# A change to a kernel

A Trainium2 kernel in raw Bass. Each change is traced through the code before it is run; then its result is given, and at the end why.

## The inputs

From the reference program:

~~~python
D_MODEL = 1024
BATCH = 1
SEQ = 512
DEPTH = 2
N_MIXERS = 2
N_Q_HEADS = 16
N_KV_HEADS = 2
HEAD_DIM = 64
QKV_DIM = (N_Q_HEADS + 2 * N_KV_HEADS) * HEAD_DIM
WINDOW = 128
ATTN_BLOCK = 128
N_REL_BUCKETS = 32
REL_MAX_DISTANCE = 128
CONV_DIM = D_MODEL
CONV_WIDTH = 3
N_GROUPS = 4
EXPERTS_PER_GROUP = 8
N_EXPERTS = N_GROUPS * EXPERTS_PER_GROUP
TOP_K_IN_GROUP = 2
EXPERT_FF = 512
MOE_BLOCK = 128
RMS_EPS = 1e-5
N_ATTN_LAYERS = (DEPTH + 1) // 2
N_CONV_LAYERS = DEPTH // 2
kernel_name = "hybrid_swa_shortconv_hmoe"
_drawn_inputs = setup_inputs
def setup_inputs(seed: int = 0) -> dict:
    key = jax.random.key(seed)
    ks = jax.random.split(key, 24)
    f32 = jnp.float32
    nrm = lambda k, shape, s: (jax.random.normal(k, shape, f32) * s)
    D = D_MODEL
    return {
        "x": nrm(ks[0], (BATCH, SEQ, D), 1.0),
        "norm_mix": 1.0 + nrm(ks[1], (DEPTH, D), 0.02),
        "norm_ffn": 1.0 + nrm(ks[2], (DEPTH, D), 0.02),
        "final_norm": 1.0 + nrm(ks[3], (D,), 0.02),
        "rel_bias": nrm(ks[4], (N_REL_BUCKETS, N_Q_HEADS), 0.5),
        "attn_w_qkv": nrm(ks[5], (N_ATTN_LAYERS, D, QKV_DIM), D ** -0.5),
        "attn_b_qkv": nrm(ks[6], (N_ATTN_LAYERS, QKV_DIM), 0.02),
        "attn_w_o": nrm(ks[7], (N_ATTN_LAYERS, N_Q_HEADS * HEAD_DIM, D), (N_Q_HEADS * HEAD_DIM) ** -0.5),
        "attn_b_o": nrm(ks[8], (N_ATTN_LAYERS, D), 0.02),
        "attn_sinks": nrm(ks[9], (N_ATTN_LAYERS, N_Q_HEADS), 1.0),
        "conv_w_in": nrm(ks[10], (N_CONV_LAYERS, D, 3 * CONV_DIM), D ** -0.5),
        "conv_w": nrm(ks[11], (N_CONV_LAYERS, CONV_WIDTH, CONV_DIM), CONV_WIDTH ** -0.5),
        "conv_w_out": nrm(ks[12], (N_CONV_LAYERS, CONV_DIM, D), CONV_DIM ** -0.5),
        "moe_w_group": nrm(ks[13], (DEPTH, D, N_GROUPS), D ** -0.5),
        "moe_b_group": nrm(ks[14], (DEPTH, N_GROUPS), 0.01),
        "moe_w_expert": nrm(ks[15], (DEPTH, D, N_EXPERTS), D ** -0.5),
        "moe_b_expert": nrm(ks[16], (DEPTH, N_EXPERTS), 0.01),
        "moe_w_gate_up": nrm(ks[17], (DEPTH, N_EXPERTS, D, 2 * EXPERT_FF), D ** -0.5),
        "moe_w_down": nrm(ks[18], (DEPTH, N_EXPERTS, EXPERT_FF, D), EXPERT_FF ** -0.5),
    }
def setup_inputs(seed=0):
    import zlib
    import numpy as np
    out = dict(_drawn_inputs(seed))
    spreads = {}
    factors = {}
    for name, (base, spread) in spreads.items():
        noise = np.random.default_rng([zlib.crc32(name.encode()), seed]).standard_normal(out[name].shape)
        drawn = base * np.exp(spread * noise) if base else spread * noise
        out[name] = __import__('jax').numpy.asarray(drawn.astype(out[name].dtype))
    for name, factor in factors.items():
        out[name] = (out[name] * factor).astype(out[name].dtype)
    return out
~~~

## The kernel

This version passes the check below. Parts that the changes do not touch are left out, as marked.

~~~python
from contextlib import ExitStack
import concourse.bass as bass
from concourse import mybir
P = 128
F32R = mybir.dt.float32r
F32 = mybir.dt.float32
I32 = mybir.dt.int32
U32 = mybir.dt.uint32
ALU = mybir.AluOpType
ACT = mybir.ActivationFunctionType
X = mybir.AxisListType.X
BLOCK = 64
# ... lines 13 to 30 left out
def build_trunk(nc, x, norm_mix, norm_ffn, final_norm, rel_bias, w_qkv, b_qkv, w_o, b_o, sinks,
                w_in, conv_w, w_out, w_group, b_group, w_expert, b_expert, w_gate_up, w_down, out):
    _, T, D = x.shape
    TT, DT = T // P, D // P
    L, E = w_gate_up.shape[0], w_gate_up.shape[1]
    FF = w_down.shape[2]
    FT = FF // P
    NG = w_group.shape[2]
    EG = E // NG
    H = sinks.shape[1]
    HD = 64
    KV = (w_qkv.shape[2] - H * HD) // (2 * HD)
    HG = H // KV
    GP = 8
    NR = GP + E
    ROUNDS = T // BLOCK
    HALF = D // 2
# ... lines 48 to 52 left out
    with ExitStack() as ctx:
        def sb(name, shape, dt=F32):
            return ctx.enter_context(nc.sbuf_tensor(name, shape, dt))
        def sem(name):
            return ctx.enter_context(nc.semaphore(name))
# ... lines 58 to 63 left out
        with ExitStack() as first:
            plain = {k: first.enter_context(nc.sbuf_tensor(k, shape, F32)) for k, shape in shared.items()}
        rounded = {k: sb(k + "_parts", shape, F32R) for k, shape in shared.items()}
        big, small, xr, xt, arena = (plain[k] for k in shared)
        h = sb("h", [P, TT, D])
        gain = sb("gain", [P, D])
        ident = sb("ident", [P, P])
# ... lines 71 to 86 left out
        ps = [ctx.enter_context(nc.psum_tensor(f"ps{i}", [P, 512], F32)) for i in range(8)]
# ... lines 88 to 106 left out
        scores = cut(2, HG, 2 * P)
# ... lines 108 to 118 left out
        rden = cut(3, HG)
# ... lines 120 to 129 left out
        def parts(a):
            return bass.AP(tensor=rounded[a.tensor.name], offset=a.offset, ap=[list(x) for x in a.ap])
        xt_low = xr[:].rearrange("p t (d c) -> p d t c", c=P)
        spare = small[:].rearrange("p s a b -> p (s a b)")
# ... lines 134 to 149 left out
        x_high = cut(TT, D)
# ... lines 151 to 176 left out
        query_in = sem("query_in")
# ... lines 178 to 184 left out
        h_biased = sem("h_biased")
        values_ready = sem("values_ready")
        h_ready = sem("h_ready")
        squares = sem("squares")
# ... lines 189 to 194 stand in the diff
        keys_ready = sem("keys_ready")
        xt_even = sem("xt_even")
# ... lines 197 to 200 left out
        qk_ps = sem("qk_ps")
        qk_ready = sem("qk_ready")
        score_ps = sem("score_ps")
        score_ready = sem("score_ready")
# ... lines 205 to 207 left out
        pT_ps = sem("pT_ps")
        pT_ready = sem("pT_ready")
        o_ps = sem("o_ps")
        rden_ready = sem("rden_ready")
        scaled_dve = sem("scaled_dve")
        scaled_act = sem("scaled_act")
        wo_high = sem("wo_high")
        wo_split = sem("wo_split")
        values_ps = sem("values_ps")
        oT_high = sem("oT_high")
        oT_ready = sem("oT_ready")
        mix_ps = sem("mix_ps")
        mix_used = sem("mix_used")
        gates_ps = sem("gates_ps")
        c_ready = sem("c_ready")
        conv_ready = sem("conv_ready")
        logits_ps = sem("logits_ps")
# ... lines 225 to 229 left out
        x_high_ready = sem("x_high_ready")
# ... lines 231 to 233 left out
        class Stage:
            def __init__(self, tag):
# ... lines 236 to 239 left out
                self.gu_done = sem(f"gu_done_{tag}")
# ... lines 241 to 244 left out
                self.down_done = sem(f"down_done_{tag}")
                self.row_ready = [sem(f"row_ready{j}_{tag}") for j in range(2)]
                self.scattered = [sem(f"scattered{j}_{tag}") for j in range(2)]
        main = [Stage(f"m{l}") for l in range(L)]
# ... lines 249 to 251 left out
        QUARTERS = 4
        QC = D // QUARTERS
# ... lines 254 to 279 stand in the diff
            w = big[:, q % BIG_SLOTS].rearrange("p a b -> p (a b)")[:, 0:DT * 3 * QC].rearrange(
                "p (a n) -> p a n", n=QC)[:, :, j * P - q * QC:(j + 1) * P - q * QC]
            return w, spare[:, j % 2 * CONV_W:(j % 2 + 1) * CONV_W].rearrange("p (a n) -> p a n", n=P)
        def out_weights(k):
            at = 2 * CONV_W + k * D if k < 2 else (k - 2) * D
            return big[:, QUARTERS % BIG_SLOTS, k, :], spare[:, at:at + D]
        def out_weights_wait(eng, k):
            if k >= 2:
                eng.wait_ge(gates_ps, DT - 1 if k < 5 else DT)
        block = ctx.enter_context(nc.Block())
        @block.sync
        def _(sp):
            def load_experts_over(l):
                sp.wait_ge(route_ready, l + 1)
                most = sp.value_load(fullest[0:1, 0:1], min_val=0, max_val=T)
                with sp.If(most > BLOCK):
                    with sp.Fori(1, ROUNDS) as r:
                        with sp.If(most > r * BLOCK):
# ... lines 298 to 305 left out
                            sp.wait_ge(over[l].down_done, r * E)
# ... lines 307 to 310 left out
                    sp.nop()
                with sp.Else():
# ... lines 313 to 320 stand in the diff
                        if n < RING:
                            sp.wait_ge(*early_free[n])
                        else:
                            before, used = divmod(n - RING, PIECES)
                            if used < 4:
                                sp.wait_ge(main[l].gu_done, 4 * before + used + 1)
                            else:
                                sp.wait_ge(main[l].down_done, 2 * before + used - 4 + 1)
# ... lines 329 to 332 left out
                        sp.dma_start(ring[l][n % RING], w).then_inc(ring_in[n % RING], 16)
# ... lines 334 to 357 left out
            sp.dma_start(br[:, 0:NG], b_group[0:1, :].to_broadcast([P, NG])).then_inc(router_in[0], 16)
            sp.dma_start(br[:, GP:NR], b_expert[0:1, :].to_broadcast([P, E])).then_inc(router_in[0], 16)
            load_experts(0)
            load_experts_over(0)
            for q in range(QUARTERS):
                if q == 1:
                    load_rows(0)
# ... lines 365 to 371 stand in the diff
                    sp.dma_start(dst[:, :, g, :], w_in[0, :, g * D + q * QC:g * D + (q + 1) * QC]
                                 .rearrange("(k p) n -> p k n", p=P)).then_inc(conv_in[q % 2], 16)
            sp.wait_ge(gates_ps, (QUARTERS - BIG_SLOTS + 1) * QC // P)
            sp.dma_start(big[:, QUARTERS % BIG_SLOTS], w_out[0].rearrange("(k p) n -> p k n", p=P)).then_inc(w_out_in, 16)
# ... lines 376 to 378 left out
            for t in range(TT):
                sp.wait_ge(xr_ready, 4 * TT + t + 1)
                sp.dma_start(out[0, t * P:(t + 1) * P, :], xr[:, t, :]).then_inc(out_done, 16)
            sp.wait_ge(out_done, 16 * TT)
        @block.gpsimd
        def _(pool):
            nc.gpsimd.memset(eps[:], RMS_EPS).then_inc(eps_ready, 1)
            nc.gpsimd.memset(ident[:], 0.0).then_inc(pool_step, 1)
# ... lines 387 to 398 left out
            w, high = key_value_weights()
            pool.wait_ge(kv_in, 16)
            for v in range(2):
                cols = slice(v * KV * HD, (v + 1) * KV * HD)
                nc.gpsimd.tensor_copy(parts(high[:, :, cols]), w[:, :, cols]).then_inc(kv_high, 1)
# ... lines 404 to 417 stand in the diff
            def scatter(S, l, j, i):
                pool.wait_ge(S.row_ready[j], i + 1)
# ... lines 420 to 422 left out
                    in_=y_rows[:, j, :], in_offset=None,
                    bounds_check=2 * NONE - 1, oob_is_err=False).then_inc(S.scattered[j], 16)
# ... lines 425 to 430 stand in the diff
                        .then_inc(x_split, 1)
                with pool.Fori(0, PAIRS) as i:
# ... lines 433 to 454 left out
        def _(act):
            def load_gain(i):
                src = [norm_mix[0:1, :], norm_ffn[0:1, :], norm_mix[1:2, :], norm_ffn[1:2, :],
                       final_norm.rearrange("(a d) -> a d", a=1)][i]
                act.dma_start(gain[:], src.to_broadcast([P, D])).then_inc(gain_in, 16)
            def load_router(l):
                act.dma_start(wr[:, :, 0:NG], w_group[l].rearrange("(p k) n -> p k n", p=P)).then_inc(router_in[l], 16)
                act.dma_start(wr[:, :, GP:NR], w_expert[l].rearrange("(p k) n -> p k n", p=P)).then_inc(router_in[l], 16)
                act.dma_start(br[:, 0:NG], b_group[l:l + 1, :].to_broadcast([P, NG])).then_inc(router_in[l], 16)
                act.dma_start(br[:, GP:NR], b_expert[l:l + 1, :].to_broadcast([P, E])).then_inc(router_in[l], 16)
            def root(i, t):
# ... lines 466 to 472 stand in the diff
                                     accum_out=ss[:, t:t + 1]).then_inc(squares, 1)
                act.wait_ge(squares, TT * i + t + 1)
                if i > 0:
                    act.wait_ge(xr_ready, TT * (i - 1) + t + 1)
                nc.scalar.activation(rstd[:, t:t + 1], ss[:, t:t + 1], ACT.Sqrt,
                                     bias=eps[:], scale=1.0 / D).then_inc(root_ready, 1)
            def take_turned(i, t):
                if i in (0, 2):
                    if i == 2 and t == 0:
                        act.wait_ge(h_ready, 2)
                    for half in range(2):
                        act.wait_ge(xt_ps, 8 * i + 2 * t + half + 1)
                        nc.scalar.activation(parts(xt[:, 4 * half:4 * half + 4, t * P:(t + 1) * P]),
                                             ps[(2 * t + half) % 4][:].rearrange("p (a b) -> p a b", b=P), ACT.Copy)\
                            .then_inc(xt_high, 1)
                    return
# ... lines 489 to 495 stand in the diff
                        take_turned(i, t - 1)
                    root(i, t)
                    if t >= 1 and i in (0, 2):
                        take_turned(i, t - 1)
                if i < 4:
                    take_turned(i, TT - 1)
                    act.wait_ge(xr_ready, TT * (i + 1))
                if i in (0, 2):
                    load_gain(i + 1)
# ... lines 505 to 508 left out
            def split_high(w, high):
# ... lines 510 to 516 stand in the diff
            act.wait_ge(qk_ready, 1)
            nc.scalar.activation(keys[HD:P, 0, :], keys[0:HD, 0, :], ACT.Copy)
            nc.scalar.activation(keys[0:HD, 1, :], keys[HD:P, 1, :], ACT.Copy).then_inc(keys_ready, 1)
# ... lines 520 to 550 stand in the diff
                    att_exp(u + 1)
# ... lines 552 to 559 stand in the diff
                act.wait_ge(shift_ready, 2 * l + 2)
                nc.scalar.activation(rt[:, :, 20:21], rt[:, :, 20:21], ACT.Exp).then_inc(exp_ready, 1)
            def take_picked(S, i):
                act.wait_ge(S.gathered, i * 3 + 1)
                for half in range(2):
                    nc.scalar.activation(picked[:, half * HALF:(half + 1) * HALF], ps[half][:], ACT.Copy)\
# ... lines 566 to 588 left out
            def experts(l):
# ... lines 590 to 597 left out
                with act.If(most > BLOCK):
# ... lines 599 to 607 left out
                        act.nop()
# ... lines 609 to 615 stand in the diff
            def split_conv(j):
# ... lines 617 to 619 left out
                if j >= 2:
                    act.wait_ge(gates_ps, j - 1)
# ... lines 622 to 652 left out
        def _(pe):
            def turn_tile(i, t):
                pe.wait_ge(xr_ready, TT * i + t + 1)
                for half in range(2):
                    f = 2 * t + half
                    if f >= 4:
                        pe.wait_ge(xt_odd if half else xt_even, TT * i + (f - 4) // 2 + 1)
                    for a in range(4):
                        d = half * 4 + a
                        mm = nc.tensor.transpose(ps[f % 4][:, a * P:(a + 1) * P],
                                                 xr[:, t, d * P:(d + 1) * P], ident[:])
                    mm.then_inc(xt_ps, 1)
                if t == TT - 1:
                    pe.wait_ge(xt_even, TT * (i + 1))
                    pe.wait_ge(xt_odd, TT * (i + 1))
# ... lines 668 to 670 left out
            def split_product(bank, left, left_low, right, right_low, start, stop):
                for a, b in ((left, right), (left, right_low), (left_low, right)):
                    mm = nc.tensor.matmul(bank, parts(a), parts(b), start=start and a is left and b is right,
                                          stop=stop and a is left_low)
                return mm
# ... lines 676 to 682 left out
            w, high = key_value_weights()
            for v in range(2):
                pe.wait_ge(kv_split, v + 1)
                cols = slice(v * KV * HD, (v + 1) * KV * HD)
                for k in range(DT):
# ... lines 688 to 708 stand in the diff
                        pe.wait_ge(score_ready, 8 * (u - 1) + hh + 4)
                    j, half = (g * HG + hh) // 2, hh % 2
                    slot = half * 4 + hh // 2
                    bank, col = slot // 2, (slot % 2) * 2 * P
                    r0 = half * HD
                    mm = nc.tensor.matmul(ps[bank][:, col:col + hi * P],
                                          queries(n)[r0:r0 + HD, j, :],
                                          keys[r0:r0 + HD, g, (TT - 1 - n) * P:(TT - 1 - n + hi) * P],
# ... lines 717 to 740 stand in the diff
                last = 0 if n == 0 else 1
                for c in range(last + 1):
                    for half in range(2):
                        mm = nc.tensor.matmul(ps[6][half * HD:(half + 1) * HD, :],
                                              values[:, TT - 1 - n + c, g * HD:(g + 1) * HD],
# ... lines 746 to 760 stand in the diff
                    pe.wait_ge(router_in[l], 16 * (4 + (3 if l else 0)))
                pe.wait_ge(xt_even, TT * (2 * l + 1) + t + 1)
                pe.wait_ge(xt_odd, TT * (2 * l + 1) + t + 1)
                for d in range(DT):
                    mm = nc.tensor.matmul(ps[4][:, t * NR:(t + 1) * NR], xt[:, d, t * P:(t + 1) * P], wr[:, d, :],
                                          start=(d == 0), stop=(d == DT - 1))
                mm.then_inc(logits_ps, 1)
            def keep_busy(n):
                for _ in range(n):
                    nc.tensor.matmul(ps[5][:], ident[:], ident[:].unsqueeze(1).to_broadcast([P, 4, P]),
                                     start=True, stop=True)
            def project(first, i, product):
                for t in range(TT):
                    for ks in ([range(5), range(5, DT)] if t == 0 else [range(DT)]):
                        for half in range(2):
                            f = 2 * t + half
                            if f >= 2:
                                pe.wait_ge(mix_used, first + f - 1)
                            for k in ks:
                                mm = product(ps[6 + f % 2][:], t, half, k)
                            if k == DT - 1:
                                mm.then_inc(mix_ps, 1)
                            if t >= 1 and half == 0:
                                turn_tile(i, t - 1)
                    if t >= 1:
                        logits(i // 2, t - 1)
                keep_busy(3)
# ... lines 788 to 802 stand in the diff
                nc.tensor.matmul(ranks[:, 0:TT], upper[:], marks, start=True, stop=False)
                for t in range(TT - 1):
                    mm = nc.tensor.matmul(ranks[:, t + 1:TT], ones[:],
                                          marks[:, t:t + 1, :].to_broadcast([P, TT - 1 - t, E]),
                                          start=False, stop=(t == TT - 2))
                mm.then_inc(rank_ps, 1)
            def count(l):
                for t in range(TT):
                    mm = nc.tensor.matmul(ps[7][:, 0:E], ones[:], marks[:, t, :], start=(t == 0), stop=(t == TT - 1))
                mm.then_inc(rank_ps, 1)
            def pick(S, i):
                pe.wait_ge(S.selected, i + 1)
                for t in range(TT):
                    for x in (x_high, xr):
                        for half in range(2):
                            mm = nc.tensor.matmul(ps[half][:], parts(sel[:, t].rearrange("p j s -> p (j s)")),
# ... lines 819 to 821 left out
            def turn_picked(S, i):
# ... lines 823 to 825 left out
                for d in range(DT):
                    if d % 4 == 0:
                        pe.wait_ge(S.rows_taken, i * 4 + d // 4 + 1)
                    mm = nc.tensor.transpose(ps[d // 4][:, (d % 4) * P:(d % 4 + 1) * P],
# ... lines 830 to 917 left out
            for j in range(DT):
                w, high = conv_weights(j)
                pe.wait_ge(w_split, CONV_SPLIT + j + 1)
                if j >= 2:
                    pe.wait_ge(conv_ready, j - 1)
                for g in range(3):
                    for k in range(DT):
                        mm = split_product(ps[3 * (j % 2) + g][:], high[:, 3 * k + g, :], w[:, 3 * k + g, :],
                                           xt[:, k, :], xt_low[:, k], k == 0, k == DT - 1)
                mm.then_inc(gates_ps, 1)
            def conv_product(bank, t, half, k):
                if t == 0 and half == 0:
                    pe.wait_ge(w_split, CONV_SPLIT + DT + k + 1)
                w, high = out_weights(k)
                cols = slice(half * HALF, (half + 1) * HALF)
                rows = slice(t * P, (t + 1) * P)
# ... lines 934 to 940 stand in the diff
        def _(dve):
            steps = [0]
            V = nc.vector
            def step(ins):
                ins.then_inc(dve_step, 1)
                steps[0] += 1
                dve.wait_ge(dve_step, steps[0])
            def norm_tile(i, t):
                dve.wait_ge(root_ready, TT * i + t + 1)
                step(V.reciprocal(rstd[:, t:t + 1], rstd[:, t:t + 1]))
                if t == 0:
                    dve.wait_ge(gain_in, 16 * (i + 1))
                out, hs, gs = xr[:, t, :], h[:, t, :], gain[:]
                if i in (1, 3):
                    out = out.rearrange("q (k p) -> q p k", p=P)
                    hs, gs = (a.rearrange("q (p k) -> q p k", p=P) for a in (hs, gs))
                V.scalar_tensor_tensor(out=out, in0=hs, scalar=rstd[:, t:t + 1],
                                       in1=gs, op0=ALU.mult, op1=ALU.mult).then_inc(xr_ready, 1)
            def take_turned(i, t):
                if i in (0, 2):
                    for half in range(2):
                        dve.wait_ge(xt_high, TT * i + 2 * t + half + 1)
                        ds = slice(4 * half, 4 * half + 4)
                        V.tensor_tensor(parts(xt_low[:, ds, t]), ps[(2 * t + half) % 4][:].rearrange(
                            "p (a b) -> p a b", b=P), parts(xt[:, ds, t * P:(t + 1) * P]), ALU.subtract)\
                            .then_inc(xt_odd if half else xt_even, 1)
                    return
                dve.wait_ge(xt_ps, 8 * i + 2 * t + 2)
                V.tensor_copy(xt[:, 4:8, t * P:(t + 1) * P],
                              ps[(2 * t + 1) % 4][:].rearrange("p (a b) -> p a b", b=P)).then_inc(xt_odd, 1)
            def norm(i, produce, ahead=False):
                if ahead:
                    produce(0)
                for t in range(TT):
                    if not ahead:
                        produce(t)
                    elif t + 1 < TT:
                        produce(t + 1)
                    norm_tile(i, t)
                    if t >= 1 and i in (0, 2):
                        take_turned(i, t - 1)
                if i < 4:
                    take_turned(i, TT - 1)
# ... lines 984 to 986 left out
            for b, lo, hi in bucket_bounds():
                x0, x1 = P - 1 + lo, P + hi
                ins = V.tensor_copy(toe[0:H, x0:x1], ps[6][0:H, b:b + 1].to_broadcast([H, x1 - x0]))
            ins.then_inc(toe_ready, 1)
# ... lines 991 to 993 left out
            def split_low(n, w, high):
                dve.wait_ge(w_high, n + 1)
                V.tensor_tensor(parts(w), w, parts(high), ALU.subtract).then_inc(w_split, 1)
            split_low(0, *query_weights(0))
            split_low(1, *query_weights(1))
            dve.wait_ge(qk_ps, 1)
            for g in range(KV):
                half = slice(g * HD, (g + 1) * HD)
                ins = V.tensor_scalar(backwards(keys[half, g, :]), ps[4][half, :], bk[half, :], None, ALU.add)
# ... lines 1003 to 1021 stand in the diff
                for hh in range(HG):
# ... lines 1023 to 1029 stand in the diff
                step(V.tensor_tensor(peak[:, b, :], peak[:, b, :], sink[:, g, :], ALU.max))
                step(V.tensor_scalar(peak[:, b, :], peak[:, b, :], -1.0, None, ALU.mult))
# ... lines 1032 to 1038 stand in the diff
                    dve.wait_ge(probs_ready, HG * u + half * 4 + 4)
                    step(V.tensor_tensor(rden[:, b, heads], sums[:, b, heads], sink_e[:, b, heads], ALU.add))
# ... lines 1041 to 1074 stand in the diff
                    dve.wait_ge(rows_in[t], 16 * (l + 1))
                    step(V.scalar_tensor_tensor(out=h[:, t, :], in0=stage[t][:, 0, :], scalar=gate1[:, t:t + 1],
                                                in1=h[:, t, :], op0=ALU.mult, op1=ALU.add))
                    V.scalar_tensor_tensor(out=h[:, t, :], in0=stage[t][:, 1, :], scalar=gate2[:, t:t + 1],
                                           in1=h[:, t, :], op0=ALU.mult, op1=ALU.add).then_inc(h_ready, 1)
                    dve.wait_ge(h_ready, TT * l + t + 1)
                return add
            def router(l):
# ... lines 1083 to 1099 left out
                for t in range(TT):
                    ins = V.max(gm[:, t, :], gp[:, t, :])
# ... lines 1102 to 1175 left out
            def experts(l):
# ... lines 1177 to 1193 left out
                with dve.If(most > BLOCK):
# ... lines 1195 to 1212 left out
                            dve.nop()
                        dve.nop()
# ... lines 1215 to 1221 stand in the diff
            norm(2, add_rows(0), ahead=True)
            split_low(CONV_SPLIT + 1, *conv_weights(1))
            for b in range(2):
                ins = V.memset(z[:, b, 0:2], 0.0)
            step(ins)
            dve.wait_ge(router_in[1], 16 * 7)
            for j in range(DT):
                b = j % 2
                dve.wait_ge(gates_ps, j + 1)
# ... lines 1231 to 1267 left out
~~~

## The check

Each version is built for the chip and then run in the instruction-level simulator with its race detector on. The run must end, and the outputs must be finite and agree with the reference within bounds. A version can fail by a data race, a semaphore race, a deadlock, NaN or inf, wrong values, a read of memory that it has not written, or a refusal by the build. The simulator fills memory that was never written with NaN and refuses most reads of bytes that still belong to an earlier tile.

## Change 1, to the kernel above

~~~diff
--- before.py
+++ after.py
@@ -189,6 +189,8 @@
         xt_high = sem("xt_high")
         w_high = sem("w_high")
         w_split = sem("w_split")
+        q_high = sem("q_high")
+        q_split = sem("q_split")
         root_ready = sem("root_ready")
         xr_ready = sem("xr_ready")
         xt_ps = sem("xt_ps")
@@ -254,26 +256,32 @@
         halves = [[big[:, s, 0:FT], big[:, s, FT:DT]] for s in range(BIG_SLOTS)]
         late_slot = late.rearrange("p a b c -> p (a b) c")
         xt_slot = xt[:].rearrange("p (a b) c -> p a (b c)", a=FT)
-        ring = [[*halves[0], late_slot, *halves[1], small[:, 0], small[:, 1], xt_slot],
+        ring = [[halves[1][0], small[:, 0], halves[0][1], halves[0][0], late_slot, halves[1][1], small[:, 1], xt_slot],
                 [*halves[1], *halves[0], small[:, 0], small[:, 1], late_slot, xt_slot]]
         def ring_loaded(eng, l, m, q, c):
             at = q * PIECES + c
             eng.wait_ge(ring_in[at % RING], m * (GROUP * PIECES // RING * 16)
                         + (at // RING + 1 + l * PAIRS * PIECES // RING) * 16)
-        CONV_SPLIT = DT
+        CONV_SPLIT = FT
         KV_W = DT * 2 * KV * HD
         def query_weights(j):
-            return big[:, 0, :, j * P:(j + 1) * P], \
-                spare[:, KV_W + j % 2 * D:KV_W + (j % 2 + 1) * D].rearrange("p (k n) -> p k n", n=P)
+            at = 2 * KV_W + (j % 2 + (2 if j in (4, 5) else 0)) * D
+            return big[:, 0, :, j * P:(j + 1) * P], spare[:, at:at + D].rearrange("p (k n) -> p k n", n=P)
         def queries(n):
             return big[:, 0, n, :].rearrange("p (j c) -> p j c", c=P)
         def key_value_weights():
-            return [spare[:, a:a + KV_W].rearrange("p (k n) -> p k n", k=DT) for a in (0, 2 * KV_W)]
+            return [spare[:, a:a + KV_W].rearrange("p (k n) -> p k n", k=DT) for a in (0, KV_W)]
         def mix_weights(k):
-            return big[:, 1, k, :], spare[:, k * D:(k + 1) * D]
-        unit_scores = [scores[:, 0], scores[:, 1], big[:, 0, TT:TT + 2, :].rearrange("p a (b c) -> p (a b) c", c=2 * P)]
-        def turned_bank(u, f):
-            return ps[(4, 5, 7)[(4 * u + f) % 3]]
+            at = (k if k < FT else (6, 7, 4, 5)[k - FT]) * D
+            return big[:, 1, k, :], spare[:, at:at + D]
+        U = TT * KV
+        def unit(u):
+            g, n = divmod(u, TT)
+            return n, g
+        unit_scores = [scores[:, b].rearrange("p (a b) c -> p a b c", b=2) for b in range(2)] + \
+            [big[:, 0, FT:DT, 0:HALF].rearrange("p a (b c) -> p a b c", c=2 * P)]
+        def turned_bank(f):
+            return ps[4 + f % 2]
         CONV_W = DT * 3 * P
         def conv_weights(j):
             q = j * P // QC
@@ -313,8 +321,9 @@
                     sp.nop()
                 sp.nop()
             def load_experts(l):
-                early_free = [(pT_ps, 4 * TT * KV)] * 3 + [(mix_ps, 2 * TT)] * 4 + [(logits_ps, TT)] if l == 0 else \
-                    [(gates_ps, DT)] * 2 + [(mix_ps, 4 * TT)] * 5 + [(logits_ps, 2 * TT)]
+                early_free = [(mix_ps, 2 * TT)] * 2 + [(pT_ps, 4 * 6), (score_ps, 2 * U), (score_ready, HG * U)] + \
+                    [(mix_ps, 4 * TT)] * 2 + [(logits_ps, TT)] if l == 0 else \
+                    [(gates_ps, DT)] * 2 + [(mix_ps, 6 * TT)] * 5 + [(logits_ps, 2 * TT)]
                 for i in range(PAIRS):
                     for c in range(PIECES):
                         n = i * PIECES + c
@@ -365,7 +374,7 @@
                 dst = big[:, q % BIG_SLOTS].rearrange("p a b -> p (a b)")[:, 0:DT * 3 * QC].rearrange(
                     "p (k g n) -> p k g n", k=DT, g=3)
                 if q < BIG_SLOTS:
-                    sp.wait_ge(*[(main[0].down_done, E - 2), (main[0].gu_done, 2 * E - 1)][q])
+                    sp.wait_ge(main[0].gu_done, 2 * E - 2 + 2 * q)
                 else:
                     sp.wait_ge(gates_ps, (q - BIG_SLOTS + 1) * QC // P)
                 for g in range(3):
@@ -404,14 +413,27 @@
                 pool.wait_ge(kv_high, v + 1)
                 nc.gpsimd.tensor_tensor(parts(w[:, :, cols]), w[:, :, cols], parts(high[:, :, cols]), ALU.subtract)\
                     .then_inc(kv_split, 1)
+            def split_query(j):
+                w, high = query_weights(j)
+                if j >= 6:
+                    pool.wait_ge(qk_ps, j - 4 + 3)
+                nc.gpsimd.tensor_copy(parts(high), w).then_inc(q_high, 1)
+                pool.wait_ge(q_high, j - 3)
+                nc.gpsimd.tensor_tensor(parts(w), w, parts(high), ALU.subtract).then_inc(q_split, 1)
+            pool.wait_ge(query_in, 16)
+            split_query(4)
+            split_query(5)
             pool.wait_ge(bo_in, 16)
             for t in range(TT):
                 pool.wait_ge(xr_ready, t + 1)
                 nc.gpsimd.tensor_tensor(h[:, t, :], h[:, t, :], bo, ALU.add).then_inc(h_biased, 1)
+            split_query(6)
+            split_query(7)
             pool.wait_ge(w_o_in, 16)
-            pool.wait_ge(qk_ps, DT + 2)
             for k in range(DT):
                 w, high = mix_weights(k)
+                if k >= FT:
+                    pool.wait_ge(qk_ps, DT if k < 6 else DT + 2)
                 nc.gpsimd.tensor_copy(parts(high), w).then_inc(wo_high, 1)
                 pool.wait_ge(wo_high, k + 1)
                 nc.gpsimd.tensor_tensor(parts(w), w, parts(high), ALU.subtract).then_inc(wo_split, 1)
@@ -425,6 +447,10 @@
             for l in range(L):
                 S = main[l]
                 for t in range(TT):
+                    if l == 0 and t == 0:
+                        pool.wait_ge(o_ps, U)
+                    pool.wait_ge(xr_ready, TT * (2 * l + 1) + t + 1)
+                    nc.gpsimd.tensor_copy(parts(x_high[:, t]), xr[:, t, :]).then_inc(x_high_ready, 1)
                     pool.wait_ge(x_high_ready, TT * l + t + 1)
                     pool.wait_ge(xt_ps, 8 * (2 * l + 1) + 2 * t + 2)
                     nc.gpsimd.tensor_tensor(parts(xr[:, t, :]), xr[:, t, :], parts(x_high[:, t]), ALU.subtract)\
@@ -466,7 +492,7 @@
                 if i == 0:
                     act.wait_ge(x_in[t], 16)
                 elif i % 2 == 1:
-                    act.wait_ge(mix_used, TT * (i - 1) + 2 * t + 2)
+                    act.wait_ge(mix_used, TT * (i + 1) + 2 * t + 2)
                 else:
                     act.wait_ge(h_ready, TT * (i // 2 - 1) + t + 1)
                 nc.scalar.activation(x_high[:, t] if i % 2 else squares_at, h[:, t, :], ACT.Square,
@@ -489,7 +515,6 @@
                 act.wait_ge(xt_ps, 8 * i + 2 * t + 1)
                 nc.scalar.activation(xt[:, 0:4, t * P:(t + 1) * P],
                                      ps[2 * t % 4][:].rearrange("p (a b) -> p a b", b=P), ACT.Copy).then_inc(xt_even, 1)
-                nc.scalar.activation(parts(x_high[:, t]), xr[:, t, :], ACT.Copy).then_inc(x_high_ready, 1)
             def norm(i):
                 for t in range(TT):
                     if t >= 1 and i in (1, 3):
@@ -510,7 +535,7 @@
                 nc.scalar.activation(parts(high), w, ACT.Copy).then_inc(w_high, 1)
             norm(0)
             act.wait_ge(query_in, 16)
-            for j in range(DT):
+            for j in range(FT):
                 if j >= 2:
                     act.wait_ge(qk_ps, j + 1)
                 split_high(*query_weights(j))
@@ -520,31 +545,32 @@
             def att_exp(u):
                 b = u % 3
                 act.wait_ge(peak_ready, u + 1)
-                hi = P if u < KV else 2 * P
+                hi = P if unit(u)[0] == 0 else 2 * P
                 nc.scalar.activation(sink_e[:, b, :], sink_e[:, b, :], ACT.Exp).then_inc(sink_ready, 1)
                 for k in range(HG):
-                    nc.scalar.activation(unit_scores[b][:, k, 0:hi], unit_scores[b][:, k, 0:hi], ACT.Exp,
+                    s = unit_scores[b][:, k // 2, k % 2, 0:hi]
+                    nc.scalar.activation(s, s, ACT.Exp,
                                          bias=peak[:, b, k:k + 1], accum_out=sums[:, b, k:k + 1])\
                         .then_inc(probs_ready, 1)
             def att_scale(u):
                 b = u % 3
-                hi = P if u < KV else 2 * P
+                hi = P if unit(u)[0] == 0 else 2 * P
                 act.wait_ge(rden_ready, 2 * u + 2)
                 for k in range(HG // 2, HG):
-                    nc.scalar.activation(unit_scores[b][:, k, 0:hi], unit_scores[b][:, k, 0:hi], ACT.Copy,
+                    s = unit_scores[b][:, k // 2, k % 2, 0:hi]
+                    nc.scalar.activation(s, s, ACT.Copy,
                                          scale=rden[:, b, k:k + 1]).then_inc(scaled_act, 1)
             def att_turn(u):
                 for f in range(4):
                     act.wait_ge(pT_ps, 4 * u + f + 1)
                     nc.scalar.activation(probsT[:, 2 * f:2 * f + 2],
-                                         turned_bank(u, f)[:].rearrange("p (a c q) -> p a c q", a=2, c=2),
+                                         turned_bank(f)[:].rearrange("p (a c q) -> p a c q", a=2, c=2),
                                          ACT.Copy).then_inc(pT_ready, 1)
             def att_take_out(u):
-                n, g = u // KV, u % KV
+                n, g = unit(u)
                 act.wait_ge(o_ps, u + 1)
                 nc.scalar.activation(parts(xt[:, 4 * g:4 * g + 4, n * P:(n + 1) * P]),
                                      ps[6][:].rearrange("p (a b) -> p a b", b=P), ACT.Copy).then_inc(oT_high, 1)
-            U = TT * KV
             att_exp(0)
             for u in range(U):
                 if u + 1 < U:
@@ -552,8 +578,14 @@
                 att_scale(u)
                 if u >= 1:
                     att_take_out(u - 1)
+                if u == U - 1:
+                    root(1, 0)
                 att_turn(u)
             att_take_out(U - 1)
+            for t in range(1, TT):
+                root(1, t)
+                take_turned(1, t - 1)
+            take_turned(1, TT - 1)
             def router(l):
                 act.wait_ge(shift_ready, 2 * l + 1)
                 nc.scalar.activation(rt[:, :, 16:20], rt[:, :, 16:20], ACT.Exp).then_inc(exp_ready, 1)
@@ -609,7 +641,6 @@
                     act.nop()
                 with act.Else():
                     act.nop()
-            norm(1)
             router(0)
             experts(0)
             load_gain(2)
@@ -688,21 +719,22 @@
                     mm = split_product(ps[4 + v][:], high[:, k, cols], w[:, k, cols], xt[:, k, :], xt_low[:, k],
                                        k == 0, k == DT - 1)
                 mm.then_inc(qk_ps, 1)
-            for j in range(DT):
+            def queries_of(j, bank):
                 w, high = query_weights(j)
+                for k in range(DT):
+                    mm = split_product(bank, high[:, k, :], w[:, k, :], xt[:, k, :], xt_low[:, k],
+                                       k == 0, k == DT - 1)
+                mm.then_inc(qk_ps, 1)
+            for j in range(FT):
                 pe.wait_ge(w_split, j + 1)
                 pe.wait_ge(qk_ready, j + 1)
-                for k in range(DT):
-                    mm = split_product(ps[4 + j % 2][:], high[:, k, :], w[:, k, :], xt[:, k, :], xt_low[:, k],
-                                       k == 0, k == DT - 1)
-                mm.then_inc(qk_ps, 1)
+                queries_of(j, ps[4 + j % 2][:])
                 if j == 1:
                     for t in range(TT):
                         mm = nc.tensor.transpose(ps[7][:, t * P:(t + 1) * P], valuesT[:, t * P:(t + 1) * P], ident[:])
                     mm.then_inc(values_ps, 1)
-            U = TT * KV
             def att_scores(u):
-                n, g = u // KV, u % KV
+                n, g = unit(u)
                 hi = 1 if n == 0 else 2
                 for hh in range(HG):
                     if u >= 1 and hh % 4 == 0:
@@ -717,24 +749,24 @@
                                           start=True, stop=True, skip_group_check=True)
                     if hh % 4 == 3:
                         mm.then_inc(score_ps, 1)
-            def att_turn(u):
-                n = u // KV
-                for f in range(4):
+            def att_turn(u, fs):
+                n, _ = unit(u)
+                for f in fs:
                     if f < 2:
                         pe.wait_ge(scaled_dve, u + 1)
                     else:
                         pe.wait_ge(scaled_act, 4 * u + 2 * f - 2)
-                    if 4 * u + f >= 3:
-                        pe.wait_ge(pT_ready, 4 * u + f - 2)
+                    if 4 * u + f >= 2:
+                        pe.wait_ge(pT_ready, 4 * u + f - 1)
                     for a in range(2):
                         for c in range(2):
                             if n == 0 and c == 1:
                                 continue
-                            mm = nc.tensor.transpose(turned_bank(u, f)[:, (2 * a + c) * P:(2 * a + c + 1) * P],
-                                                     unit_scores[u % 3][:, 2 * f + a, c * P:(c + 1) * P], ident[:])
+                            mm = nc.tensor.transpose(turned_bank(f)[:, (2 * a + c) * P:(2 * a + c + 1) * P],
+                                                     unit_scores[u % 3][:, f, a, c * P:(c + 1) * P], ident[:])
                     mm.then_inc(pT_ps, 1)
             def att_out(u):
-                n, g = u // KV, u % KV
+                n, g = unit(u)
                 if u >= 1:
                     pe.wait_ge(oT_ready, u)
                 pe.wait_ge(pT_ready, 4 * u + 4)
@@ -746,15 +778,48 @@
                                               probsT[:, half * 4:half * 4 + 4, c, :],
                                               start=(c == 0), stop=(c == last))
                 mm.then_inc(o_ps, 1)
-            pe.wait_ge(qk_ready, DT + 2)
+            def late_queries(j):
+                pe.wait_ge(q_split, j - FT + 1)
+                if j > FT:
+                    pe.wait_ge(qk_ready, j + 2)
+                queries_of(j, ps[7][:])
+            def project_heads(g, t, half, bank):
+                f = 2 * TT * g + 2 * t + half
+                if f >= 1:
+                    pe.wait_ge(mix_used, f)
+                pe.wait_ge(oT_ready, TT * g + t + 1)
+                cols = slice(half * HALF, (half + 1) * HALF)
+                for a in range(FT):
+                    k = g * FT + a
+                    w, high = mix_weights(k)
+                    if t == 0 and half == 0:
+                        pe.wait_ge(wo_split, k + 1)
+                    mm = split_product(bank, xt[:, k, t * P:(t + 1) * P], xt_low[:, k, t], high[:, cols], w[:, cols],
+                                       a == 0, a == FT - 1)
+                mm.then_inc(mix_ps, 1)
+            pe.wait_ge(qk_ready, FT + 2)
             pe.wait_ge(keys_ready, 1)
             pe.wait_ge(values_ready, 1)
             att_scores(0)
             att_scores(1)
-            for u in range(U):
+            late_queries(4)
+            att_scores(2)
+            late_queries(5)
+            att_turn(0, (0, 1))
+            late_queries(6)
+            att_turn(0, (2, 3))
+            late_queries(7)
+            att_out(0)
+            for u in range(1, U):
                 if u + 2 < U:
+                    if unit(u + 2) == (0, 1):
+                        pe.wait_ge(qk_ready, DT + 2)
                     att_scores(u + 2)
-                att_turn(u)
+                att_turn(u, (0, 1))
+                g, t = divmod(u - 1, TT)
+                project_heads(g, t, 0, ps[7][:])
+                att_turn(u, (2, 3))
+                project_heads(g, t, 1, ps[7][:])
                 att_out(u)
             def logits(l, t):
                 if t == 0:
@@ -788,15 +853,18 @@
                 turn_tile(i, TT - 1)
                 logits(i // 2, TT - 1)
                 keep_busy(5)
-            def attention_product(bank, t, half, k):
-                if t == 0 and half == 0:
-                    pe.wait_ge(wo_split, k + 1)
-                w, high = mix_weights(k)
-                cols = slice(half * HALF, (half + 1) * HALF)
-                return split_product(bank, xt[:, k, t * P:(t + 1) * P], xt_low[:, k, t], high[:, cols], w[:, cols],
-                                     k == 0, k == DT - 1)
-            pe.wait_ge(oT_ready, U)
-            project(0, 1, attention_product)
+            turn_tile(1, 0)
+            project_heads(1, TT - 1, 0, ps[7][:])
+            turn_tile(1, 1)
+            project_heads(1, TT - 1, 1, ps[7][:])
+            logits(0, 0)
+            logits(0, 1)
+            turn_tile(1, 2)
+            logits(0, 2)
+            keep_busy(2)
+            turn_tile(1, 3)
+            logits(0, 3)
+            keep_busy(4)
             def router(l):
                 pe.wait_ge(mask_ready, l + 1)
                 ranks = ps[5][:, 0:TT * E].rearrange("p (t e) -> p t e", e=E)
@@ -934,7 +1002,7 @@
                 return split_product(bank, gated[:, k, rows], gated_low[:, k, rows], high[:, cols], w[:, cols],
                                      k == 0, k == DT - 1)
             pe.wait_ge(conv_ready, DT)
-            project(2 * TT, 3, conv_product)
+            project(4 * TT, 3, conv_product)
             router(1)
             experts(1)
         @block.vector
@@ -1003,19 +1071,20 @@
             ins.then_inc(qk_ready, 1)
             dve.wait_ge(qk_ps, 2)
             V.tensor_scalar(backwards(valuesT), ps[5][:], bv, None, ALU.add).then_inc(qk_ready, 1)
-            for j in range(DT):
+            def take_queries(j, bank):
                 dve.wait_ge(qk_ps, j + 3)
-                V.tensor_scalar(big[:, 0, 0:TT, j * P:(j + 1) * P], ps[4 + j % 2][:].rearrange("p (n c) -> p n c", c=P),
+                V.tensor_scalar(big[:, 0, 0:TT, j * P:(j + 1) * P], bank[:].rearrange("p (n c) -> p n c", c=P),
                                 bq[:, j:j + 1], HD ** -0.5, ALU.add, ALU.mult).then_inc(qk_ready, 1)
-                if j + 2 < DT:
+            for j in range(FT):
+                take_queries(j, ps[4 + j % 2])
+                if j + 2 < FT:
                     split_low(j + 2, *query_weights(j + 2))
                 if j == 2:
                     dve.wait_ge(values_ps, 1)
                     V.tensor_copy(values, ps[7][:].rearrange("p (t n) -> p t n", t=TT)).then_inc(values_ready, 1)
             dve.wait_ge(bias_in, 16 * 4)
-            U = TT * KV
             def att_bias(u):
-                n, g, b = u // KV, u % KV, u % 3
+                (n, g), b = unit(u), u % 3
                 hi = P if n == 0 else 2 * P
                 if u >= 3:
                     dve.wait_ge(pT_ps, 4 * (u - 2))
@@ -1023,7 +1092,7 @@
                     if hh % 4 == 0:
                         dve.wait_ge(score_ps, 2 * u + hh // 4 + 1)
                     k = (hh % 2) * 4 + hh // 2
-                    ins = V.tensor_tensor_reduce(unit_scores[b][:, k, 0:hi], ps[k // 2][:, (k % 2) * 2 * P:(k % 2) * 2 * P + hi],
+                    ins = V.tensor_tensor_reduce(unit_scores[b][:, k // 2, k % 2, 0:hi], ps[k // 2][:, (k % 2) * 2 * P:(k % 2) * 2 * P + hi],
                                                  bias[:, g, k, 0:hi], 1.0, PAD, ALU.add, ALU.max, peak[:, b, k:k + 1])
                     ins.then_inc(score_ready, 1)
                 dve.wait_ge(score_ready, HG * (u + 1))
@@ -1032,7 +1101,7 @@
                 V.tensor_tensor(sink_e[:, b, :], sink[:, g, :], peak[:, b, :], ALU.add).then_inc(peak_ready, 1)
             def att_scale(u):
                 b = u % 3
-                hi = P if u < KV else 2 * P
+                hi = P if unit(u)[0] == 0 else 2 * P
                 dve.wait_ge(sink_ready, u + 1)
                 for half in range(2):
                     heads = slice(half * 4, half * 4 + 4)
@@ -1041,34 +1110,60 @@
                     V.reciprocal(rden[:, b, heads], rden[:, b, heads]).then_inc(rden_ready, 1)
                     if half == 0:
                         dve.wait_ge(rden_ready, 2 * u + 1)
-                        V.tensor_tensor(unit_scores[b][:, heads, 0:hi], unit_scores[b][:, heads, 0:hi],
-                                        rden[:, b, heads].unsqueeze(2).to_broadcast([P, 4, hi]),
-                                        ALU.mult).then_inc(scaled_dve, 1)
+                        s = unit_scores[b][:, 0:2, :, 0:hi]
+                        V.tensor_tensor(s, s, rden[:, b, heads].rearrange("p (a b) -> p a b", b=2).unsqueeze(3)
+                                        .to_broadcast([P, 2, 2, hi]), ALU.mult).then_inc(scaled_dve, 1)
             def att_take_out(u):
-                n, g = u // KV, u % KV
+                n, g = unit(u)
                 dve.wait_ge(oT_high, u + 1)
                 V.tensor_tensor(parts(xt_low[:, 4 * g:4 * g + 4, n]), ps[6][:].rearrange("p (a b) -> p a b", b=P),
                                 parts(xt[:, 4 * g:4 * g + 4, n * P:(n + 1) * P]), ALU.subtract).then_inc(oT_ready, 1)
+            def add_heads(g, t, half):
+                f = 2 * TT * g + 2 * t + half
+                dve.wait_ge(mix_ps, f + 1)
+                hs = h[:, t, half * HALF:(half + 1) * HALF]
+                V.tensor_tensor(hs, ps[7][:], hs, ALU.add).then_inc(mix_used, 1)
             att_bias(0)
             att_bias(1)
-            for u in range(U):
-                att_scale(u)
+            take_queries(4, ps[7])
+            att_scale(0)
+            att_bias(2)
+            take_queries(5, ps[7])
+            take_queries(6, ps[7])
+            att_scale(1)
+            take_queries(7, ps[7])
+            dve.wait_ge(h_biased, TT)
+            for u in range(1, U):
+                g, t = divmod(u - 1, TT)
                 if u + 2 < U:
                     att_bias(u + 2)
-                if u >= 1:
-                    att_take_out(u - 1)
+                att_take_out(u - 1)
+                add_heads(g, t, 0)
+                if u + 1 < U:
+                    att_scale(u + 1)
+                else:
+                    norm_tile(1, 0)
+                add_heads(g, t, 1)
             att_take_out(U - 1)
-            dve.wait_ge(h_biased, TT)
+            norm_tile(1, 1)
+            take_turned(1, 0)
+            add_heads(1, TT - 1, 0)
+            norm_tile(1, 2)
+            take_turned(1, 1)
+            add_heads(1, TT - 1, 1)
+            take_turned(1, 2)
+            norm_tile(1, 3)
+            take_turned(1, 3)
             def add_mix(l):
                 def add(t):
                     for half in range(2):
                         f = 2 * t + half
                         if half == 1 and t >= 1:
                             take_turned(2 * l + 1, t - 1)
-                        dve.wait_ge(mix_ps, 2 * TT * l + f + 1)
+                        dve.wait_ge(mix_ps, 2 * TT * (l + 1) + f + 1)
                         hs = h[:, t, half * HALF:(half + 1) * HALF]
                         V.tensor_tensor(hs, ps[6 + f % 2][:], hs, ALU.add).then_inc(mix_used, 1)
-                    dve.wait_ge(mix_used, 2 * TT * l + 2 * t + 2)
+                    dve.wait_ge(mix_used, 2 * TT * (l + 1) + 2 * t + 2)
                 return add
             def add_rows(l):
                 def add(t):
@@ -1215,7 +1310,6 @@
                     dve.nop()
                 with dve.Else():
                     dve.nop()
-            norm(1, add_mix(0))
             router(0)
             experts(0)
             split_low(CONV_SPLIT, *conv_weights(0))
~~~

### Trace

1. The hunks in order:
- Semaphores `q_high` and `q_split` are added.
- `ring[0]` is permuted. `CONV_SPLIT` becomes FT = 4, and query high halves, key/value highs and mix highs move inside `spare`.
- Units become group-major. Unit buffer 2 becomes `big[:, 0, 4:8, 0:512]`. Turned banks are 4 and 5.
- `early_free` and the conv load waits change.
- Pool splits queries 4..7, delays mix splits k >= 4, and copies `x_high`.
- ACT loses that copy. `root(1, 0)` moves inside the last unit.
- PE adds `late_queries` and `project_heads`, both in bank 7.
- DVE interleaves `take_queries`, `add_heads` and `norm_tile(1, t)`. Mix counts shift by 8.

2. Do the `spare` offsets collide? KV_W = 8*2*2*64 = 2048. Key/value weights sit at 0..2048 and their highs at 2048..4096.
- Query highs: j=0,2,6 at 4096; j=1,3,7 at 5120; j=4 at 6144; j=5 at 7168. The end is 8192.
- j=6 waits `qk_ps` 5, which is two key/value products plus j=0,1,2. j=7 waits 6, so j=3 is consumed.
- Mix highs k<4 fill 0..4096, after Pool has already waited `qk_ps` 6. k=4,5 use 6144..8192 after `qk_ps` 8, meaning queries 4 and 5 are consumed. k=6,7 use 4096..6144 after 10.
- Any other early tenant of `spare` would be in lines that are left out.

3. Do the split counts match? DVE increments `w_split` for j=0..3 only, so four, and the first conv split is number 4 = `CONV_SPLIT`. Pool's `q_high` wait is j-3, giving 1..4, and PE's `q_split` wait is j-FT+1, giving 1..4. These agree.

4. Opening interleave, bank 7. `qk_ready` reaches 6 (keys, values, j=0..3), which PE awaits with `FT + 2`, so banks 4 and 5 are drained. `values_ready` drains bank 7.
- PE: scores 0, scores 1, late 4, scores 2, late 5 (needs 7), turns, late 6 (needs 8), turns, late 7 (needs 9).
- DVE: bias 0, bias 1, take 4 (`qk_ps` 7), scale 0, bias 2, take 5, take 6, scale 1, take 7.
- Bias 2 needs scores 2, issued before late 5. Late 6 needs take 5, which follows bias 2. ACT runs exp 0, exp 1, scale 0, turn 0 and needs nothing later. There is no cycle.

5. Is bank 7 free when `project_heads(0, 0, 0)` starts? With f=0 there is no `mix_used` wait. It waits `oT_ready` 1, from `att_take_out(0)`, which DVE issues after take 7. The Trainium skill's PSUM page calls the VectorE queue strict FIFO. Several `step` waits of `att_bias(3)` also lie between. Take 7's read is past, and later products wait `mix_used` f.

6. Do late queries lose their operands? ACT writes attention output into `xt[:, 0:4, 0:P]`, and DVE writes `xt_low`, only after `o_ps` 1. `att_out(0)` is issued after late 7, and matmuls complete in program order, so all four late products have read `xt`.

7. Unit buffer 2 shares rows 4..7 with query weights. It covers columns 0..511, the weights of j=0..3, consumed before `qk_ready` 6. Late weights lie in columns 512..1023. Taken queries land in rows 0..3. Group 1 first reads columns 512 and up at unit 4, where `unit(u + 2) == (0, 1)` waits `qk_ready` 10. Disjoint and ordered.

8. Middle trip u=2. DVE: bias 4 (`pT_ps` 8, from unit 1), take_out 1, `add_heads(0, 1, 0)`, scale 3, `add_heads(0, 1, 1)`. PE: scores 4, turn 2 halves f=0,1 (`pT_ready` 7, 8), project, halves f=2,3 (9, 10), project, out 2. ACT: exp 3, scale 2, take_out 1, turn 2. Each input comes from an earlier item. Unit n=0 leaves c=1 columns of banks 4/5 unwritten by its transposes, yet query matmuls filled all 512 columns, so ACT reads defined bytes.

9. Is the new scale operand legal? `unit_scores[b][:, 0:2, :, 0:hi]` has three free dimensions, and the broadcast `rden` matches [P, 2, 2, hi]. hi=128 occurs at u=0 (b=0) and u=4 (b=1). For b=2, hi=256, so the inner two dimensions are contiguous. It fits.

10. Last trip u=7. ACT: scale 7, take_out 6, `root(1, 0)` on `mix_used` 8+2 = 10, turn 7. `add_heads(1, 0, 1)` is count 10, done at u=5.
- DVE: take_out 6, `add_heads(1, 2, 0)`, `norm_tile(1, 0)`, `add_heads(1, 2, 1)`, take_out 7. The second add needs ACT's turn 7, which follows the root; the root needs nothing from DVE at u=7. No cycle.
- `norm_tile(1, 0)` overwrites `xr[:, 0]`, that is `xt_low` of tile 0, last read by the project at u=5 and observed through `mix_ps`. Tiles 1, 2 and 3 are likewise written after their second `add_heads`.

11. Does `root(1, 0)`'s square into `x_high[:, 0]` hit a live arena piece? The cut positions are left out. A start coinciding with `scores` would put 1024 floats over buffer 0, whose unit 6 is finished once `o_ps` 7 is seen by take_out 6. The printed lines do not show whether it overlaps buffer 1 or `probsT`. Later roots follow `o_ps` 8, and Pool waits `o_ps, U`.

12. Tail: PE turn 0, project, turn 1, project (`mix_used` 15), logits 0 and 1, turn 2, logits 2, turn 3. `root(1, 3)` waits 16, given by `add_heads(1, TT - 1, 1)` after the project already issued. `turn_tile(1, 2)` waits `xt_even` 5 and `xt_odd` 5. ACT overwrites `xt` tiles only after the matching transpose, which follows that tile's projects. Bank 4 logits follow `pT_ready` 32. It closes.

13. Ring frees for l=0. The eight entries pair up:
- slot 0 (`big[:, 1, 0:4]`) and slot 1 (`small[:, 0]`): mix weights k<4, `mix_ps` 8, group 0 done.
- slot 2: buffer 2, last unit 5, `pT_ps` 24.
- slot 3: queries, `score_ps` 16.
- slot 4: `late`, every `score_ready`; its contents are left out.
- slots 5 and 6: `mix_ps` 16. Slot 7: logits.

For l=1, `mix_ps` 24 = 16 + 8.

14. Conv loads. Pieces 88..95 end in slots 0..7. Row q=0 overwrites slots 3 and 2, gate/up pieces 1 and 0 of pair 15: `gu_done` 62 = 2E-2 fits. Row q=1 overwrites slots 0 and 5; piece 93 needs 64 = 2E. Piece 88 is a down weight of pair 14, no longer named by a wait. `load_rows(0)` comes before q=1 on that queue, but its waits are left out, as is the order of down and gate/up on PE. The first conv high split into `small[:, 0]` (piece 89) rests on lines that are left out, too. This stays the weakest spot, not a shown fault.

15. `x_high` now comes from Pool. Its copy waits `xr_ready`, which follows `root_ready` and so ACT's junk square. The subtraction waits `x_high_ready` and the transpose. Both operands are in SBUF, legal for Pool.

16. No printed line yields a failure. The riskiest new access is `norm_tile(1, 0)` over `xr[:, 0]` inside the attention loop, closed by `dve.wait_ge(mix_ps, f + 1)` in `add_heads(1, 0, 1)`. The remaining doubt is a race on moved `spare` areas or on pair 14's down weights. The version is expected to pass.

Verdict before the run: it passes the check (chance of passing: 70 in 100).

### Result

The version passed the check. It also gave the right result on a Trainium2 chip.

## Why change 1 passed

A near version failed with a data race:

~~~text
RaceCondition: Single-core race (core 0)
WRITE(big) without proper synchronization with prior op READ(big) which is PE instruction #2042, but this WRITE is only synchronized with PE instructions through #2040. The current op is SDMA packets on HWDGE queue of SP (qSPDynamicHW) engines 0,1,2,3,4,5,6,7,8,9,10,11,12,13,14,15 (#115 on engine 0).
Prior Instruction I-3429 :  PE Matmult out=[dt.float32@ps2_set+32768:[[512, 64], [1, 512]]] in=[dt.float32@big_set+4608:[[16384, 128], [1, 512]], dt.float32@arena_set+5120:[[13328, 128], [1, 64]]] start_tensor_calc=True stop_tensor_calc=False tile_size=(128, 64) tile_position=(0, 64) 
[cut]
~~~

From that version to this one:

~~~diff
--- before.py
+++ after.py
@@ -375,5 +375,5 @@
                     "p (k g n) -> p k g n", k=DT, g=3)
                 if q < BIG_SLOTS:
-                    sp.wait_ge(*[(main[0].down_done, E - 2), (main[0].gu_done, 2 * E - 1)][q])
+                    sp.wait_ge(main[0].gu_done, 2 * E - 2 + 2 * q)
                 else:
                     sp.wait_ge(gates_ps, (q - BIG_SLOTS + 1) * QC // P)
~~~

The change permutes `ring[0]`, so the waits before the `conv_in` loads into `big` must cover the readers of the new last tenants.

Recount: PIECES is 6 and RING 8, so pieces 88 to 95 fill slots 0 to 7. Slots 2 and 3 are now `halves[0][1]` and `halves[0][0]`, holding pieces 90 and 91, the first two gate/up pieces of pair 15. By `4 * before + used + 1` they need `gu_done` 61 and 62. The q=1 half takes slot 5, piece 93, which needs 64. `sp.wait_ge(main[0].gu_done, 2 * E - 2 + 2 * q)` gives 62 and 64.

The near version kept `down_done` 30 and `gu_done` 63. Those fitted the old ring, where `halves[0]` held pieces 88 and 89 (downs of pair 14) and `halves[1]` held 91 and 92. Its message names a read at `big_set+4608`: row 4, column 512 of slot 0, inside piece 90. That read is PE #2042, past the #2040 that the wait covered. The pair's write is an SP DMA, likely the q=0 load, which covers elements 0 to 6143. Taken alone, its q=1 wait of 63 was also short of piece 93 (not run to that point).

The deciding rule, that a slot is refilled only after its last reader's count, comes from the code; the message confirms it.

The trace in hindsight. Step 14 decided it: it recounted 62 and 64 against pieces 91, 90 and 93, the very waits the near version lacked. 

Step 14's open doubt about piece 88 rested on the left-out PE order. The message likely closes it: `down_done` 30 reaches only PE #2040, and pair 15's read is #2042, so pair 14's downs come first; the TensorE page has matmuls complete in program order.

Step 16 ranked `norm_tile(1, 0)` as riskiest, although the shown fault lay at the conv loads. Steps 2, 11 and 13 leaned on left-out `spare`, arena and `late` lines; the passing run found no race there, on the simulated schedule.

To carry over. When a change permutes the slots of a load ring, recount which piece ends in each slot and check every later wait that reuses that memory against that piece's own completion count.
